# A change to a kernel

A Trainium2 kernel in Tile for eight cores. Each change is traced through the code before it is run; then its result is given, and at the end why.

## The inputs

From the reference program:

~~~python
D_MODEL = 1024
BATCH = 1
SEQ = 1024
DEPTH = 1
DEC_BATCH = 1
DEC_SEQ = 1024
PAST_LEN = 128
MIX_W = D_MODEL
POOL_W = MIX_W // 2
N_POOL = 4
POOL_GROUP = POOL_W // N_POOL
POOL_WINDOWS = (2, 4, 8, 16)
HEAD_DIM = 64
N_HEADS = (MIX_W - POOL_W) // HEAD_DIM
N_KV = 2
GROUP = N_HEADS // N_KV
Q_W = N_HEADS * HEAD_DIM
KV_W = N_KV * HEAD_DIM
IN_W = POOL_W + Q_W + 2 * KV_W
AX_DIM = HEAD_DIM // 2
ROPE_THETA = 10000.0
GRID_W = 64
Q_BLOCK = 128
D_FF = ((8 * D_MODEL // 3 + 255) // 256) * 256
PLE_DIM = 256
EPS = 1e-6
kernel_name = "hybrid_pool_gqa_axial_encoder"
_drawn_inputs = setup_float32
def setup_float32(seed: int = 0) -> dict:
    key = jax.random.key(0)
    ks = jax.random.split(key, 24)
    f32 = jnp.float32
    def nrm(k, shape, scale):
        return jax.random.normal(k, shape, f32) * scale
    def gain(k, shape):
        return 1.0 + 0.05 * jax.random.normal(k, shape, f32)
    return {
        "x_prompt": nrm(ks[0], (BATCH, SEQ, D_MODEL), 1.0),
        "x_sample": nrm(ks[1], (DEC_BATCH, DEC_SEQ, D_MODEL), 1.0),
        "p_prompt": nrm(ks[2], (DEPTH, BATCH, SEQ, PLE_DIM), 1.0),
        "p_sample": nrm(ks[3], (DEPTH, DEC_BATCH, DEC_SEQ, PLE_DIM), 1.0),
        "ln_mix_pre": gain(ks[4], (DEPTH, D_MODEL)),
        "ln_mix_post": gain(ks[5], (DEPTH, D_MODEL)),
        "w_in": nrm(ks[6], (DEPTH, D_MODEL, IN_W), D_MODEL ** -0.5),
        "pool_w": nrm(ks[7], (DEPTH, N_POOL, POOL_GROUP, POOL_GROUP), POOL_GROUP ** -0.5),
        "pool_scale": gain(ks[8], (DEPTH, POOL_W)),
        "q_norm": gain(ks[9], (DEPTH, HEAD_DIM)),
        "k_norm": gain(ks[10], (DEPTH, HEAD_DIM)),
        "w_out": nrm(ks[11], (DEPTH, MIX_W, D_MODEL), MIX_W ** -0.5),
        "ln_ffn_pre": gain(ks[12], (DEPTH, D_MODEL)),
        "ln_ffn_post": gain(ks[13], (DEPTH, D_MODEL)),
        "w_gate": nrm(ks[14], (DEPTH, D_MODEL, D_FF), D_MODEL ** -0.5),
        "w_up": nrm(ks[15], (DEPTH, D_MODEL, D_FF), D_MODEL ** -0.5),
        "w_down": nrm(ks[16], (DEPTH, D_FF, D_MODEL), D_FF ** -0.5),
        "w_ple_proj": nrm(ks[17], (DEPTH, PLE_DIM, D_MODEL), PLE_DIM ** -0.5),
        "w_ple_gate": nrm(ks[18], (DEPTH, D_MODEL, D_MODEL), D_MODEL ** -0.5),
        "b_ple_gate": nrm(ks[19], (DEPTH, D_MODEL), 0.02),
    }
def setup_float32(seed=0):
    import zlib
    import numpy as np
    out = dict(_drawn_inputs(seed))
    spreads = {}
    factors = {'q_norm': 8.0, 'k_norm': 8.0, 'b_ple_gate': 29.053}
    for name, (base, spread) in spreads.items():
        noise = np.random.default_rng([zlib.crc32(name.encode()), seed]).standard_normal(out[name].shape)
        drawn = base * np.exp(spread * noise) if base else spread * noise
        out[name] = __import__('jax').numpy.asarray(drawn.astype(out[name].dtype))
    for name, factor in factors.items():
        out[name] = (out[name] * factor).astype(out[name].dtype)
    return out
def setup_inputs():
    return {k: jnp.asarray(v).astype(jnp.bfloat16) for k, v in setup_float32(0).items()}
~~~

## The kernel

This version passes the check below. Parts that the changes do not touch are left out, as marked.

~~~python
import contextlib
import numpy as np
import concourse.bass as bass
import concourse.tile as tile
from concourse import mybir
from concourse.kernels.custom_comms.operand import DstId, remote_transfer
from concourse.libnrt import PhysicalAddress, get_dma_mask_from_physical, logical_to_physical_core_id
BF = mybir.dt.bfloat16
F16 = mybir.dt.float16
F32 = mybir.dt.float32
ALU = mybir.AluOpType
ACT = mybir.ActivationFunctionType
AX = mybir.AxisListType
_SHARD = ("core_a", "core_b", "hbm")
EPS = 1e-6
WINDOWS = (2, 4, 8, 16)
MSCALE = 256.0
# ... lines 18 to 22 left out
def _tables():
# ... lines 24 to 36 left out
    for g, w in enumerate(WINDOWS):
        lo = np.clip(t - w // 2, 0, 1023)
        hi = np.clip(t + (w - 1 - w // 2), 0, 1023)
# ... lines 40 to 46 left out
def kernel(tc, ins, outs):
# ... lines 48 to 52 left out
    ones_d = nc.inline_tensor(np.full((1, 4096), MSCALE, np.float16), name="ones_tab")
    id16_d = nc.inline_tensor(np.eye(128, dtype=np.float16), name="ident_tab")
    xs = [ins["x_prompt"], ins["x_sample"]]
    ps = [ins["p_prompt"], ins["p_sample"]]
    w_in, w_out = ins["w_in"][0], ins["w_out"][0]
    w_gate, w_up, w_down = ins["w_gate"][0], ins["w_up"][0], ins["w_down"][0]
    w_pg, w_pp = ins["w_ple_gate"][0], ins["w_ple_proj"][0]
    ET = mybir.EngineType
    pid = nc.partition_id()
    with contextlib.ExitStack() as stack, (
        tc.sbuf_pool(name="wr", bufs=8)) as wr, (
        tc.sbuf_pool(name="cst", bufs=1)) as cst, (
        tc.sbuf_pool(name="act", bufs=1)) as act, (
        tc.sbuf_pool(name="tmp", bufs=2)) as tmp, (
# ... lines 67 to 69 left out
        p1 = ph1.enter_context(tc.sbuf_pool(name="p1", bufs=1))
        def pbank(shape, dt=F32, tag="st", bufs=3):
            return ps_pool.tile(shape, dt, name="ps_" + tag, tag=tag, bufs=bufs)
        def pbig(shape, dt=F32):
            return ps_pool.tile(shape, dt, name="ps_s", tag="s", bufs=2)
        warm = cst.tile([128, 512], BF, name="warm")
        nc.vector.memset(warm[:], 0.0)
        wps = pbig([128, 2, 512])
        for i in range(9):
            nc.tensor.matmul(wps[:, 0, :], lhsT=warm[:, 0:128], rhs=warm[:], start=True, stop=True)
        nc.scalar.preload_act_table(ACT.Exp)
        x_sb = act.tile([128, 2, 1024], BF, name="x_sb")
        for t in range(2):
            nc.sync.dma_start(out=x_sb[:, t, :], in_=xs[t][0, bass.ds(pid * 128, 128), :])
        id16 = cst.tile([128, 128], F16, name="id16")
        nc.scalar.dma_start(out=id16[:], in_=id16_d[:, :])
        g8 = cst.tile([8, 2, 128], BF, name="g8")
        nc.scalar.dma_start(out=g8[:, 0, :], in_=ins["ln_mix_pre"][0].rearrange("(a b) -> a b", a=8))
        qkn = cst.tile([128, 2, 64], BF, name="qkn")
        nc.scalar.dma_start(out=qkn[:, 0, :], in_=ins["k_norm"][0].partition_broadcast(128))
        rope = cst.tile([128, 128], F32, name="rope")
        nc.scalar.dma_start(out=rope[:], in_=rope_d[bass.ds(pid * 128, 128), :])
        nc.scalar.dma_start(out=qkn[:, 1, :], in_=ins["q_norm"][0].partition_broadcast(128))
        xh_sb = tmp.tile([128, 1024], BF, name="xh_sb", tag="h", bufs=2)[0:32, :]
        why = "pid is in range(8)"
        left = nc.s_assert_within((pid > 0) * (pid * 128 - 8), 0, 1016, skip_runtime_bounds_check_because=why)
        right = nc.s_assert_within((pid < 7) * (pid * 128 + 128), 0, 1016, skip_runtime_bounds_check_because=why)
        for t in range(2):
            nc.gpsimd.dma_start(out=xh_sb[t * 16:t * 16 + 8, :], in_=xs[t][0, bass.ds(left, 8), :])
            nc.gpsimd.dma_start(out=xh_sb[t * 16 + 8:t * 16 + 16, :], in_=xs[t][0, bass.ds(right, 8), :])
        hmask = cst.tile([32, 1], F32, name="hmask")
        nc.gpsimd.dma_start(out=hmask[:], in_=mask_d[bass.ds(pid * 32, 32), :])
        def wtile(src, ncols, pool=None, bufs=None):
            pool = pool or wr
            t_ = pool.tile([128, 4096], BF, name="wr", tag="wr")
            v = t_[:, 0:src.shape[1] * ncols].rearrange("p (a n) -> p a n", n=ncols)
            d = nc.sync.dma_start(out=v, in_=src)
# ... lines 107 to 144 stand in the diff
            return tmp.tile([128, 2], F32, name="ss", tag="ss", bufs=6)
        def square(src, acc, parts=128):
# ... lines 147 to 153 stand in the diff
            v = vtile()
            nc.vector.tensor_scalar(out=v[:, 0:1], in0=ss[:, 0:1], scalar1=1.0 / 1024, scalar2=eps, op0=ALU.mult, op1=ALU.add)
            nc.vector.scalar_tensor_tensor(out=v[:, 1:2], in0=ss[:, 1:2], scalar=1.0 / 1024, in1=v[:, 0:1], op0=ALU.mult, op1=ALU.add)
            return v[:, 1:2]
        hT = p1.tile([128, 8, 2, 144], F16, name="hT")
        gT = cst.tile([128, 2, 8], F32, name="gT")
        def gain_T(i):
            pg8 = pbank([128, 8], BF, tag="o", bufs=1)
            nc.tensor.transpose(pg8[:], g8[:, i, :], idb[0:8, 0:8])
            nc.vector.tensor_copy(gT[:, i, :], pg8[:])
        def x_T(t):
            pt = pbank([128, 8, 128], BF)
            for k in range(8):
                nc.tensor.transpose(pt[:, k, :], x_sb[:, t, k * 128:(k + 1) * 128], idb[:])
            for hf in range(2):
                ks = slice(hf * 4, hf * 4 + 4)
                nc.vector.tensor_tensor(out=hT[:, ks, t, 8:136], in0=pt[:, ks, :], in1=gT[:, 0, ks].unsqueeze(2).to_broadcast([128, 4, 128]), op=ALU.mult)
        gain_T(0)
        ssx = sstile()
        for t in range(2):
            x_T(t)
            square(x_sb[:, t, :], ssx[:, t:t + 1])
        epsx = cst.tile([128, 2], F32, name="epsx")
        vx = vtile()[:, 0:2]
        nc.vector.tensor_scalar(out=vx, in0=ssx[:], scalar1=1.0 / 1024, scalar2=EPS, op0=ALU.mult, op1=ALU.add)
        nc.vector.tensor_scalar(out=epsx[:], in0=vx, scalar1=EPS, scalar2=None, op0=ALU.mult)
        rx = power(vx, n=2)
        def table(i, sc):
            C = cst.tile([128, 64], F32, name=f"C{i}")
            S = cst.tile([128, 64], F32, name=f"S{i}")
            gn = qkn[:, i, :]
            nc.vector.scalar_tensor_tensor(out=C[:], in0=gn, scalar=sc, in1=rope[:, 0:64], op0=ALU.mult, op1=ALU.mult)
            gp = gn.rearrange("p (i two) -> p i two", two=2)
            Sv = S[:].rearrange("p (i two) -> p i two", two=2)
            rv = rope[:, 64:128].rearrange("p (i two) -> p i two", two=2)
            for a in range(2):
                nc.vector.scalar_tensor_tensor(out=Sv[:, :, a], in0=gp[:, :, 1 - a], scalar=sc, in1=rv[:, :, a], op0=ALU.mult, op1=ALU.mult)
            return C, S
        def rope_square(src, na, nb):
            n = na * nb
            sq = tmp.tile([128, 512], F32, name="sq", tag="t2k", bufs=4)
            nc.scalar.activation(sq[:, 0:n * 64].rearrange("p (a b d) -> p a b d", a=na, d=64), src, ACT.Square)
            return sq
        def rope_norm(src, sq, na, nb, tab, eps_ap, out, eng):
            C, S = tab
            n = na * nb
            sh = [128, na, nb, 64]
            hsh = [128, na, nb, 32]
            V = nc.vector
            def v4(t_):
                return t_[:, 0:n * 64].rearrange("p (a b d) -> p a b d", a=na, d=64)
            def h4(ap, a):
                return ap.rearrange("p a b (i two) -> p a b i two", two=2)[:, :, :, :, a]
            ss = tmp.tile([128, 16], F32, name="ssh", tag="ssh", bufs=3)
            t1 = tmp.tile([128, 512], F32, name="t1", tag="t2k", bufs=4)
            t2 = tmp.tile([128, 512], F32, name="t2", tag="t2k", bufs=4)
# ... lines 210 to 235 stand in the diff
                nc.tensor.matmul(pkv[:, t, :], lhsT=hT[:, k, t, 8:136], rhs=wkv[:, k, :], start=(k == 0), stop=(k == 7))
        kro = tmp.tile([128, 2, 2, 64], F16, name="kro", tag="kro", bufs=1)
# ... lines 238 to 245 stand in the diff
        qaug = p1.tile([65, 2, 2, 2, 2, 128], F16, name="qaug")
        pqs = [None, None]
        def q_proj(t, k0, k1):
            if k0 == 0:
                pqs[t] = pbig([128, 2, 512])
            for k in range(k0, k1):
                nc.tensor.matmul(pqs[t][:, 0, :], lhsT=hT[:, k, t, 8:136], rhs=wq[:, k, :], start=(k == 0), stop=(k == 7))
        def q_view(t):
            return pqs[t][:, 0, :].rearrange("p (a h d) -> p a h d", a=1, d=64)
        def q_norm(t, sq, eng):
            qro = tmp.tile([128, 4, 2, 64], F16, name="qro", tag="qro", bufs=2)
            rope_norm(q_view(t), sq, 1, 8, tab_q, epsx[:, t:t + 1], qro[:].rearrange("p j g d -> p g j d"), eng)
            return qro
        def q_transpose(t, qro):
            pqt = pbank([128, 4, 128], F16)
            for j in range(4):
                nc.tensor.transpose(pqt[:, j, :], qro[:, j, :, :].rearrange("p g d -> p (g d)"), id16[:])
# ... lines 263 to 289 stand in the diff
            phv = ph[:].rearrange("p k (t s e) -> p k t s e", t=2, s=2)
# ... lines 291 to 308 stand in the diff
            nc.tensor.matmul(prb[:, 256:288], lhsT=ones[0:32, :], rhs=dg[0:32, 2, 0:32], start=True, stop=True)
            nc.scalar.copy(rb[:, :, 8:136], prb[:, 0:256].rearrange("p (t e) -> p t e", t=2))
# ... lines 311 to 329 stand in the diff
        w_out_r = w_out.rearrange("(ko p) n -> p ko n", p=128)
        wo = [wtile(w_out_r[:, 4 * i:4 * i + 4, :], 1024)[0] for i in range(2)]
# ... lines 332 to 338 stand in the diff
        wu_r = w_up.rearrange("(ko p) n -> p ko n", p=128)
        wgt, wut = [], []
        def load_gu(i, pg=None, pu=None):
            n = min(512, 2816 - 512 * i)
            wgt.append(wtile(wg_r[:, :, 512 * i:512 * i + n], n, pg)[0])
# ... lines 344 to 391 stand in the diff
                nc.tensor.matmul(pe[:], lhsT=pT[:, t, k, :], rhs=wpp[:, k, hf * 512:(hf + 1) * 512], start=(k == 0), stop=(k == 1))
            nc.scalar.mul(e_sb[:, t, hf * 512:(hf + 1) * 512], pe[:], 0.5)
        pmaxs = [tmp.tile([128, 2, 2, 2], F32, name=f"pmax{n}", tag="pmax", bufs=4) for n in range(4)]
        def s_unit(n, j2, c):
            t, h = n // 2, n % 2
# ... lines 397 to 403 stand in the diff
            mx = tmp.tile([128, 4], F32, name="mx", tag="mx", bufs=2)
            nc.vector.tensor_tensor(out=mx[:].rearrange("p (g j) -> p g j", g=2), in0=pmaxs[n][:, 0], in1=pmaxs[n][:, 1], op=ALU.max)
            negms[n] = tmp.tile([128, 4], F16, name="negm", tag="negm", bufs=2)
            nc.vector.tensor_scalar(out=negms[n][:], in0=mx[:], scalar1=-1.0 / MSCALE, scalar2=None, op0=ALU.mult)
        def m_row(n):
            t, h = n // 2, n % 2
            pm = pbank([128, 512])
            for i in range(4):
                nc.tensor.matmul(pm[64:65, i * 128:(i + 1) * 128], lhsT=negms[n][:, i:i + 1], rhs=id16[:], start=True, stop=True)
            nc.scalar.copy(qaug[64:65, t, h].rearrange("p g j k -> p (g j k)"), pm[64:65, :])
        attns = [tmp.tile([128, 2, 4, 64], BF, name=f"attn{t}", tag="attn", bufs=2) for t in range(2)]
        LAG = 2
        def attn_steps(n):
            t, h = n // 2, n % 2
            po = pbank([128, 4, 65], tag="o", bufs=1)
            pend = []
            def pv(kb, PT):
                for i in range(4):
                    nc.tensor.matmul(po[:, i, :], lhsT=PT[:, i, :], rhs=vaug[:, kb, t, i // 2, :], start=(kb == 0 and i == 0), stop=(kb == 7 and i == 3), skip_group_check=True)
# ... lines 423 to 429 stand in the diff
                if len(pend) > LAG:
                    pv(*pend.pop(0))
                yield
            for a_ in pend:
                pv(*a_)
            rs = tmp.tile([128, 4], F32, name="rs", tag="rs", bufs=2)
            nc.vector.reciprocal(rs[:].unsqueeze(2), po[:, :, 64:65])
            nc.vector.tensor_tensor(out=attns[t][:, :, 2 * h:2 * h + 2, :], in0=po[:, :, 0:64].rearrange("p (g j) d -> p g j d", g=2),
                                    in1=rs[:].rearrange("p (g j) -> p g j", g=2).unsqueeze(3).to_broadcast([128, 2, 2, 64]), op=ALU.mult)
        def attn_T(n):
            t, h = n // 2, n % 2
            pa = pbank([128, 2, 128], BF)
            for g in range(2):
                nc.tensor.transpose(pa[:, g, :], attns[t][:, g, 2 * h:2 * h + 2, :].rearrange("p j d -> p (j d)"), idb[:])
            for g in range(2):
                nc.scalar.copy(mixT[:, 4 + 2 * g + h, t, :], pa[:, g, :])
        def chain():
# ... lines 447 to 457 stand in the diff
            n = i // 4
            if i % 4 == 3:
                neg_max(n)
            if i % 4 == 0 and n:
# ... lines 462 to 475 stand in the diff
        def post_norm(src, ss, gain, base, out, eps):
            r = power(mean_eps(ss, eps))
            n = tmp.tile([128, 1024], F32, name="n", tag="n", bufs=1)
            for hf in range(2):
                sl = slice(hf * 512, hf * 512 + 512)
                nc.vector.scalar_tensor_tensor(out=n[:, sl], in0=src[:, hf, :], scalar=r, in1=gain[:, sl], op0=ALU.mult, op1=ALU.mult)
            nc.gpsimd.tensor_tensor(out=out[:, 0:512], in0=n[:, 0:512], in1=base[:, 0:512], op=ALU.add)
            nc.vector.tensor_tensor(out=out[:, 512:1024], in0=n[:, 512:1024], in1=base[:, 512:1024], op=ALU.add)
        pmx, pss = [None, None], [None, None]
        def w_out_steps(t):
            pmx[t] = pbig([128, 2, 512])
            pss[t] = sstile()
            for hf in range(2):
                for i, k in enumerate(KO):
                    nc.tensor.matmul(pmx[t][:, hf, :], lhsT=mixT[:, k, t, :], rhs=wo[k // 4][:, k % 4, hf * 512:(hf + 1) * 512], start=(i == 0), stop=(i == 7))
                    if i == 7:
                        square(pmx[t][:, hf, :], pss[t][:, hf:hf + 1])
                    yield
        hs = [None, None]
# ... lines 495 to 513 stand in the diff
            i, o = b // 4, (b % 4) * 128
            n = nt * 128
            for a, w in enumerate((wgt, wut)):
                for k in range(8):
                    nc.tensor.matmul(pg[:, a, 0:n], lhsT=w[i][:, k, o:o + 128], rhs=h2T[:, k, t0:t0 + nt, :].rearrange("p t e -> p (t e)"), start=(k == 0), stop=(k == 7))
            th = tmp.tile([128, 256], F32, name="th", tag="th", bufs=3)
            nc.scalar.activation(th[:, 0:n], pg[:, 0, 0:n], ACT.Tanh, scale=0.5)
# ... lines 521 to 556 stand in the diff
        for i in range(3, 5):
            load_gu(i, wr2, wr2)
        load_gu(5, wr2, wr)
        wd_r = w_down.rearrange("(ko p) n -> p ko n", p=128)
        wd = []
        for i in range(6):
            n = min(4, 22 - 4 * i)
            wd.append(wtile(wd_r[:, 4 * i:4 * i + n, :], 1024)[0])
        gains["ln_ffn_post"] = p2.tile([128, 1024], BF, name="ln_ffn_post")
# ... lines 566 to 572 stand in the diff
            ffn(b, 0, 2)
        x2 = p2.tile([128, 2, 1024], F32, name="x2")
        x2T = p2.tile([128, 8, 2, 128], BF, name="x2T")
        gath = [wr2.tile([128, 4096], BF, name="wr", tag="wr").rearrange("p (r f) -> p r f", r=8) for i in range(4)]
        xbs = [None, None]
        def down(t):
            pd = pbig([128, 2, 512])
            ss = sstile()
            for hf in range(2):
                for k in range(22):
                    nc.tensor.matmul(pd[:, hf, :], lhsT=aT[:, k, t, :], rhs=wd[k // 4][:, k % 4, hf * 512:(hf + 1) * 512], start=(k == 0), stop=(k == 21))
                square(pd[:, hf, :], ss[:, hf:hf + 1])
            post_norm(pd, ss, gains["ln_ffn_post"], x1[:, t, :], x2[:, t, :], 4 * EPS)
            xbs[t] = tmp.tile([128, 1024], BF, name="xb", tag="h", bufs=2)
            for hf in (1, 0):
                nc.scalar.copy(xbs[t][:, hf * 512:hf * 512 + 512], x2[:, t, hf * 512:hf * 512 + 512])
        def x2_T(t):
            pt = pbank([128, 8, 128], BF)
            for k in (4, 5, 6, 7, 0, 1, 2, 3):
                nc.tensor.transpose(pt[:, k, :], xbs[t][:, k * 128:(k + 1) * 128], idb[:])
            for hf in (1, 0):
                nc.vector.tensor_copy(x2T[:, hf * 4:hf * 4 + 4, t, :], pt[:, hf * 4:hf * 4 + 4, :])
# ... lines 595 to 597 left out
        with tc.collective(replica_groups=[list(range(8))], shared_outs=[gt[:] for gt in gath], sems=4) as cc:
            for t in range(2):
                if t == 1:
                    x2_T(1)
                for hf in range(2):
                    sl = slice(hf * 512, (hf + 1) * 512)
                    pgt = pbank([128, 512])
# ... lines 605 to 607 left out
                    sg = tmp.tile([128, 512], F32, name="sgm", tag="t2k", bufs=4)
                    nc.scalar.activation(sg[:], pgt[:], ACT.Tanh, scale=0.5)
                    m = tmp.tile([128, 512], F32, name="eg", tag="t2k", bufs=4)
                    nc.vector.scalar_tensor_tensor(out=m[:], in0=sg[:], scalar=1.0, in1=e_sb[:, t, sl], op0=ALU.add, op1=ALU.mult)
                    y = tmp.tile([128, 512], BF, name="y", tag="y", bufs=4)
                    nc.vector.tensor_tensor(out=y[:], in0=m[:], in1=x2[:, t, sl], op=ALU.add)
                    i = t * 2 + hf
                    cc.remote_dma_broadcast_einops(gath[i][:], y[:], remote_sem=cc.sems[i], repeat="R p f -> S p R f")
            for i in range(4):
                cc.wait_inc(cc.sems[i], 16, acquire=[gath[i][:]])
        for i in range(4):
            t, hf = i // 2, i % 2
            nc.sync.dma_start(out=outs[t][0, :, hf * 512:(hf + 1) * 512].rearrange("(r p) f -> p r f", p=128), in_=gath[i][:])
        stack.close()
~~~

## The check

Each version is built for the chip and then run in the instruction-level simulator with its race detector on. The run must end, and the outputs must be finite and agree with the reference within bounds. A version can fail by a data race, a semaphore race, a deadlock, NaN or inf, wrong values, a read of memory that it has not written, or a refusal by the build. The simulator fills memory that was never written with NaN and refuses most reads of bytes that still belong to an earlier tile. Tile gives a tile its slot at its first write; tiles of one tag take their slots in the order in which the code first writes them, while other ready work may be reordered; a deadlock over slots is found when the kernel is built.

## Change 1, to the kernel above

~~~diff
--- before.py
+++ after.py
@@ -107,38 +107,29 @@
             return v, d
         w_in_r = w_in.rearrange("(ko p) n -> p ko n", p=128)
         wkv, _ = wtile(w_in_r[:, :, 1024:1280], 256)
-        kaug = p1.tile([65, 2, 2, 1024], F16, name="kaug")
-        nc.sync.dma_start(out=kaug[64:65].rearrange("o g t k -> o (g t k)"), in_=ones_d[:, :])
+        kaug = p1.tile([65, 8, 2, 2, 128], F16, name="kaug")
+        nc.sync.dma_start(out=kaug[64:65].rearrange("o r g t k -> o (r g t k)"), in_=ones_d[:, :])
         icnt = p1.tile([128, 4, 128], F16, name="icnt")
         nc.sync.dma_start(out=icnt[:].rearrange("p a b -> p (a b)"), in_=cnt_d[bass.ds(pid, 1), :].flatten().partition_broadcast(128))
-        wq, _ = wtile(w_in_r[:, :, 512:1024], 512)
-        wu, _ = wtile(w_in_r[:, :, 0:512], 512)
+        wq = wr.tile([128, 4096], BF, name="wr", tag="wr").rearrange("p (a n) -> p a n", n=512)
+        for hf in range(2):
+            nc.sync.dma_start(out=wq[:, 4 * hf:4 * hf + 4, :], in_=w_in_r[:, 4 * hf:4 * hf + 4, 512:1024])
+        nc.sync.dma_start(out=g8[:, 1, :], in_=ins["ln_ffn_pre"][0].rearrange("(a b) -> a b", a=8))
         p_sb = p1.tile([128, 2, 256], BF, name="p_sb")
         for t in range(2):
             nc.sync.dma_start(out=p_sb[:, t, :], in_=ps[t][0, 0])
-        wpp, _ = wtile(w_pp.rearrange("(ko p) n -> p ko n", p=128), 1024)
+        wu, _ = wtile(w_in_r[:, :, 0:512], 512)
         ones = cst.tile([128, 128], F16, name="ones")
         nc.vector.memset(ones[:], 1.0)
         onesb = cst.tile([1, 128], BF, name="onesb")
         nc.vector.memset(onesb[:], 1.0)
-        mhalf = cst.tile([128, 4], F32, name="mhalf")
+        mhalf = cst.tile([128, 8], F32, name="mhalf")
         nc.vector.memset(mhalf[:], -0.5)
         vaug = p1.tile([128, 8, 2, 2, 65], BF, name="vaug")
-        nc.vector.memset(vaug[:, :, :, :, 64:65], 1.0)
+        mine_v = p1.tile([128, 2, 2, 65], BF, name="mine_v")
+        nc.vector.memset(mine_v[:, :, :, 64:65], 1.0)
         idb = cst.tile([128, 128], BF, name="idb")
         nc.vector.tensor_copy(idb[:], id16[:])
-        I32 = mybir.dt.int32
-        def newton_steps(v, n):
-            a = tmp.tile([128, 16], F32, name="nwa", tag="nwa", bufs=2)[:, 0:n]
-            y = tmp.tile([128, 16], F32, name="nwy", tag="nwy", bufs=4)[:, 0:n]
-            V = nc.vector
-            st = [lambda: V.tensor_scalar(out=a.bitcast(I32), in0=v.bitcast(I32), scalar1=1, scalar2=None, op0=ALU.logical_shift_right),
-                  lambda: V.tensor_scalar(out=y.bitcast(I32), in0=a.bitcast(I32), scalar1=-1.0, scalar2=float(0x5f3759df), op0=ALU.mult, op1=ALU.add)]
-            for _ in range(2):
-                st += [lambda: V.tensor_tensor(out=a, in0=y, in1=y, op=ALU.mult),
-                       lambda: V.scalar_tensor_tensor(out=a, in0=a, scalar=-0.5, in1=v, op0=ALU.mult, op1=ALU.mult),
-                       lambda: V.scalar_tensor_tensor(out=y, in0=a, scalar=1.5, in1=y, op0=ALU.add, op1=ALU.mult)]
-            return y, st
         def vtile():
             return tmp.tile([128, 16], F32, name="var", tag="var", bufs=4)
         def sstile():
@@ -147,7 +138,7 @@
             junk = tmp.tile([128, 1024], BF, name="junk", tag="junk", bufs=1)[0:parts, 0:src.free_size()]
             nc.scalar.activation(junk, src, ACT.Square, accum_out=acc)
         def power(v, parts=128, n=1):
-            r = tmp.tile([128, 2], F32, name="rstd", tag="rstd", bufs=6)[0:parts, 0:n]
+            r = tmp.tile([128, 8], F32, name="rstd", tag="rstd", bufs=6)[0:parts, 0:n]
             nc.gpsimd.tensor_tensor(out=r, in0=v, in1=mhalf[0:parts, 0:n], op=ALU.pow)
             return r
         def mean_eps(ss, eps):
@@ -210,26 +201,20 @@
             def bc(ap, shape):
                 return ap.unsqueeze(1).unsqueeze(1).to_broadcast(shape)
             S2 = S[:].rearrange("p (i two) -> p i two", two=2)
-            V.tensor_tensor(out=v4(t1), in0=src, in1=bc(C[:], sh), op=ALU.mult)
             V.tensor_reduce(out=ss[:, 0:n], in_=sq[:, 0:n * 64].rearrange("p (h d) -> p h d", d=64), axis=AX.X, op=ALU.add)
             v = vtile()
-            y, st = newton_steps(v[:, 0:n], n)
-            V.tensor_tensor(out=h4(v4(t2), 0), in0=h4(src, 1), in1=bc(S2[:, :, 0], hsh), op=ALU.mult)
             V.scalar_tensor_tensor(out=v[:, 0:n].rearrange("p (a b) -> p a b", a=na), in0=ss[:, 0:n].rearrange("p (a b) -> p a b", a=na),
                                    scalar=1.0 / 64, in1=eps_ap.unsqueeze(2).to_broadcast([128, na, nb]), op0=ALU.mult, op1=ALU.add)
-            V.tensor_tensor(out=h4(v4(t2), 1), in0=h4(src, 0), in1=bc(S2[:, :, 1], hsh), op=ALU.mult)
-            st[0]()
-            if eng is V:
-                eng.tensor_tensor(out=t1[:, 0:n * 64], in0=t1[:, 0:n * 64], in1=t2[:, 0:n * 64], op=ALU.add)
-                for f in st[1:]:
-                    f()
-            else:
-                for f in st[1:]:
-                    f()
-                eng.tensor_tensor(out=t1[:, 0:n * 64], in0=t1[:, 0:n * 64], in1=t2[:, 0:n * 64], op=ALU.add)
+            y = power(v[:, 0:n], n=n)
+            V.tensor_tensor(out=v4(t1), in0=src, in1=bc(C[:], sh), op=ALU.mult)
+            for a in range(2):
+                V.tensor_tensor(out=h4(v4(t2), a), in0=h4(src, 1 - a), in1=bc(S2[:, :, a], hsh), op=ALU.mult)
+            eng.tensor_tensor(out=t1[:, 0:n * 64], in0=t1[:, 0:n * 64], in1=t2[:, 0:n * 64], op=ALU.add)
             eng.tensor_tensor(out=out, in0=v4(t1), in1=y.rearrange("p (a b) -> p a b", a=na).unsqueeze(3).to_broadcast(sh), op=ALU.mult)
-        mine = p1.tile([128, 512], F16, name="mine")
-        every = p1.tile([128, 8, 512], F16, name="every")
+        tab_k = table(0, 1.0)
+        mine_k = p1.tile([128, 2, 128], F16, name="mine_k")
+        mine_ka = p1.tile([64, 2, 2, 128], F16, name="mine_ka")
+        every = p1.tile([128, 8, 2, 128], F16, name="every")
         pkv = pbank([128, 2, 256], tag="o", bufs=1)
         for t in range(2):
             for k in range(8):
@@ -238,8 +223,7 @@
         pk_src = pkv[:, :, 0:128].rearrange("p t (g d) -> p t g d", g=2)
         ksq = rope_square(pk_src, 2, 2)
         for t in range(2):
-            nc.scalar.activation(mine[:, 256 + t * 128:384 + t * 128].bitcast(BF), pkv[:, t, 128:256], ACT.Copy, scale=rx[:, t:t + 1])
-        tab_k = table(0, 1.0)
+            nc.scalar.activation(mine_v[:, t, :, 0:64], pkv[:, t, 128:256].rearrange("p (g d) -> p g d", g=2), ACT.Copy, scale=rx[:, t:t + 1])
         rope_norm(pk_src, ksq, 2, 2, tab_k, epsx[:], kro[:], nc.vector)
         tab_q = table(1, 0.125)
         qT = p1.tile([128, 2, 4, 128], F16, name="qT")
@@ -263,27 +247,32 @@
             nc.scalar.copy(qT[:, t, :, :], pqt[:])
             for g in range(2):
                 nc.vector.tensor_copy(qaug[0:64, t, :, g, :, :], qT[g * 64:(g + 1) * 64, t, :, :].rearrange("p (h j) k -> p h j k", h=2))
+        for i in range(3):
+            nc.tensor.matmul(wps[:, 0, :], lhsT=warm[:, 0:128], rhs=warm[:], start=True, stop=True)
         q_proj(0, 0, 8)
+        ssh = sstile()[0:32, 0:1]
+        square(xh_sb, ssh, 32)
         qsq0 = rope_square(q_view(0), 1, 8)
-        q_proj(1, 0, 4)
         pk = pbank([128, 2, 128], F16)
         for t in range(2):
             nc.tensor.transpose(pk[:, t, :], kro[:, t, :, :].rearrange("p g d -> p (g d)"), id16[:])
-        nc.vector.tensor_copy(mine[:, 0:256].rearrange("p (t d) -> p t d", t=2), pk[:])
+        pka = pbank([128, 2, 2, 128], F16)
+        for g in range(2):
+            for t in range(2):
+                nc.tensor.transpose(pka[0:64, g, t, :], kro[:, t, g, :], id16[:])
+        nc.vector.tensor_copy(mine_k[:], pk[:])
+        nc.scalar.copy(mine_ka[:], pka[0:64])
+        vh = vtile()[0:32, 0:1]
+        nc.vector.tensor_scalar(out=vh, in0=ssh, scalar1=1.0 / 1024, scalar2=EPS, op0=ALU.mult, op1=ALU.add)
         ue = p1.tile([128, 4, 288], F32, name="ue")
         rb = p1.tile([128, 2, 144], F32, name="rb")
-        ssh = sstile()[0:32, 0:1]
-        square(xh_sb, ssh, 32)
-        vh = vtile()[0:32, 0:1]
-        nc.vector.tensor_scalar(out=vh, in0=ssh, scalar1=1.0 / 1024, scalar2=EPS, op0=ALU.mult, op1=ALU.add)
-        with tc.collective(replica_groups=[list(range(8))], shared_outs=[every[:]], sems=1) as cc:
-            (recv,) = cc.sems
-            inc = cc.remote_dma_broadcast_einops(every[:], mine[:], remote_sem=recv, repeat="R p f -> S p R f")
+        GB = [list(range(8))]
+        with tc.collective(replica_groups=GB, shared_outs=[every[:], kaug[0:64], vaug[:]], sems=3) as cc:
+            inc = cc.remote_dma_broadcast_einops(every[:].rearrange("p r t k -> p r (t k)"), mine_k[:].rearrange("p t k -> p (t k)"), remote_sem=cc.sems[0], repeat="R p f -> S p R f")
+            inc = cc.remote_dma_broadcast_einops(kaug[0:64].rearrange("p r g t k -> p r (g t k)"), mine_ka[:].rearrange("p g t k -> p (g t k)"), remote_sem=cc.sems[1], repeat="R p f -> S p R f")
+            inc = cc.remote_dma_broadcast_einops(vaug[:].rearrange("p r t g d -> p r (t g d)"), mine_v[:].rearrange("p t g d -> p (t g d)"), remote_sem=cc.sems[2], repeat="R p f -> S p R f")
             trigger = cc.last_trigger
             rh = power(vh, 32)
-            q_proj(1, 4, 8)
-            qsq1 = rope_square(q_view(1), 1, 8)
-            q0 = q_norm(0, qsq0, nc.vector)
             ph = pbank([128, 8, 32], BF)
             for k in range(8):
                 nc.tensor.transpose(ph[:, k, :], xh_sb[:, k * 128:(k + 1) * 128], idb[0:32, 0:32])
@@ -291,18 +280,32 @@
             for t in range(2):
                 for s in range(2):
                     nc.vector.tensor_tensor(out=hT[:, :, t, s * 136:s * 136 + 8], in0=phv[:, :, t, s, :], in1=gT[:, 0, :].unsqueeze(2).to_broadcast([128, 8, 8]), op=ALU.mult)
+            q_proj(1, 0, 8)
+            q0 = q_norm(0, qsq0, nc.vector)
+            qsq1 = rope_square(q_view(1), 1, 8)
             rhm = tmp.tile([32, 1], F32, name="rhm", tag="rhm", bufs=1)
             nc.vector.tensor_tensor(out=rhm[:], in0=rh, in1=hmask[:], op=ALU.mult)
             dg = p1.tile([128, 3, 128], F16, name="dg")
             for t in range(2):
                 nc.vector.tensor_scalar(out=dg[:, t, :], in0=id16[:], scalar1=rx[:, t:t + 1], scalar2=None, op0=ALU.mult)
             nc.vector.tensor_scalar(out=dg[0:32, 2, 0:32], in0=id16[0:32, 0:32], scalar1=rhm[:], scalar2=None, op0=ALU.mult)
+            pT = p1.tile([128, 2, 2, 128], BF, name="pT")
+            ppt = pbank([128, 2, 2, 128], BF)
+            for t in range(2):
+                for k in range(2):
+                    nc.tensor.transpose(ppt[:, t, k, :], p_sb[:, t, k * 128:(k + 1) * 128], idb[:])
+            nc.scalar.copy(pT[:], ppt[:])
             def u_proj(g):
                 pu = pbank([128, 288])
                 for k in range(8):
                     nc.tensor.matmul(pu[:], lhsT=wu[:, k, g * 128:(g + 1) * 128], rhs=hT[:, k, :, :].rearrange("p t e -> p (t e)"), start=(k == 0), stop=(k == 7))
                 nc.scalar.copy(ue[:, g, :], pu[:])
+            def u_scale(g):
+                nc.gpsimd.tensor_tensor(out=ue[:, g, :], in0=ue[:, g, :], in1=rb[:].rearrange("p t e -> p (t e)"), op=ALU.mult)
             u_proj(0)
+            gain_T(1)
+            u_proj(1)
+            q_transpose(0, q0)
             prb = pbank([128, 288], tag="o", bufs=1)
             for t in range(2):
                 nc.tensor.matmul(prb[:, t * 128:(t + 1) * 128], lhsT=ones[:], rhs=dg[:, t, :], start=True, stop=True)
@@ -311,19 +314,15 @@
             prh = prb[:, 256:288].rearrange("p (t s e) -> p t s e", t=2, s=2)
             for s in range(2):
                 nc.scalar.copy(rb[:, :, s * 136:s * 136 + 8], prh[:, :, s, :])
-            q_transpose(0, q0)
-            u_proj(1)
             q1 = q_norm(1, qsq1, nc.gpsimd)
-            for g in range(2):
-                nc.gpsimd.tensor_tensor(out=ue[:, g, :], in0=ue[:, g, :], in1=rb[:].rearrange("p t e -> p (t e)"), op=ALU.mult)
-            u_proj(2)
-            q_transpose(1, q1)
-            u_proj(3)
-            for g in range(2, 4):
-                nc.gpsimd.tensor_tensor(out=ue[:, g, :], in0=ue[:, g, :], in1=rb[:].rearrange("p t e -> p (t e)"), op=ALU.mult)
-            cc.wait_inc(recv, inc, acquire=[every[:]])
+            u_scale(0)
+            u_scale(1)
+            cc.wait_inc(cc.sems[0], inc, acquire=[every[:]])
+            cc.wait_inc(cc.sems[1], inc, acquire=[kaug[0:64]])
+            cc.wait_inc(cc.sems[2], inc, acquire=[vaug[:]])
         poolw = p1.tile([128, 4, 128], BF, name="poolw")
-        first = nc.sync.dma_start(out=poolw[:], in_=ins["pool_w"][0].rearrange("g c d -> c g d"))
+        wpp, first = wtile(w_pp.rearrange("(ko p) n -> p ko n", p=128), 1024)
+        nc.sync.dma_start(out=poolw[:], in_=ins["pool_w"][0].rearrange("g c d -> c g d"))
         tc.add_manual_dep(first.ins, trigger.ins.name, mybir.DependencyInfo(mybir.DependencyClass.Sync, mybir.DependencyReason.DATA), reason="the exchange goes first")
         pscale = p1.tile([128, 512], BF, name="pscale")
         nc.sync.dma_start(out=pscale[:], in_=ins["pool_scale"][0].partition_broadcast(128))
@@ -332,7 +331,6 @@
         gains = {}
         gains["ln_mix_post"] = cst.tile([128, 1024], BF, name="ln_mix_post")
         nc.sync.dma_start(out=gains["ln_mix_post"][:], in_=ins["ln_mix_post"][0].partition_broadcast(128))
-        nc.sync.dma_start(out=g8[:, 1, :], in_=ins["ln_ffn_pre"][0].rearrange("(a b) -> a b", a=8))
         bple = cst.tile([1, 1024], BF, name="bple")
         nc.sync.dma_start(out=bple[:], in_=ins["b_ple_gate"][0:1, :])
         wg_r = w_gate.rearrange("(ko p) n -> p ko n", p=128)
@@ -344,48 +342,34 @@
             wut.append(wtile(wu_r[:, :, 512 * i:512 * i + n], n, pu)[0])
         for i in range(3):
             load_gu(i)
-        def kaug_fill(t, eng):
-            for g in range(2):
-                eng(kaug[0:64, g, t, :].rearrange("p (r k) -> p r k", r=8), every[g * 64:(g + 1) * 64, :, t * 128:(t + 1) * 128])
-        def vaug_fill(t, eng):
-            eng(vaug[:, :, t, :, 0:64], every[:, :, 256 + t * 128:256 + (t + 1) * 128].bitcast(BF).rearrange("p r (g d) -> p r g d", g=2))
         mixT = act.tile([128, 8, 2, 128], BF, name="mixT")
         mT = p1.tile([128, 4, 2, 128], BF, name="mT")
-        uev = ue[:].rearrange("p g (t e) -> p g t e", t=2)
-        prev = uev
-        for g in range(4):
-            w = WINDOWS[g]
-            sh = max(1, w // 4)
-            lo, hi = w // 2, 144 - (w // 2 - 1)
-            a = p1.tile([128, 4, 2, 144], F32, name="a", tag="a", bufs=2)
-            src = prev if g == 0 else prev[:, 1:5 - g]
-            if g == 0:
-                i0, i1 = src[:, :, :, lo - 1:hi - 1], src[:, :, :, lo:hi]
-            else:
-                i0, i1 = src[:, :, :, lo - sh:hi - sh], src[:, :, :, lo + sh:hi + sh]
-            for t in range(2):
-                nc.gpsimd.tensor_tensor(out=a[:, 0:4 - g, t, lo:hi], in0=i0[:, :, t], in1=i1[:, :, t], op=ALU.add)
-            md = tmp.tile([128, 2, 128], F32, name="md", tag="md", bufs=2)
-            nc.gpsimd.tensor_tensor(out=md[:], in0=a[:, 0, :, 8:136], in1=icnt[:, g:g + 1, :].to_broadcast([128, 2, 128]), op=ALU.mult)
-            nc.gpsimd.tensor_tensor(out=mT[:, g, :, :], in0=md[:], in1=uev[:, g, :, 8:136], op=ALU.subtract)
-            prev = a
-            if g == 1:
-                kaug_fill(1, nc.gpsimd.tensor_copy)
-                vaug_fill(1, nc.gpsimd.tensor_copy)
+        def mixer():
+            uev = ue[:].rearrange("p g (t e) -> p g t e", t=2)
+            prev = uev
+            for g in range(4):
+                w = WINDOWS[g]
+                sh = max(1, w // 4)
+                lo, hi = w // 2, 144 - (w // 2 - 1)
+                a = p1.tile([128, 4, 2, 144], F32, name="a", tag="a", bufs=2)
+                src = prev if g == 0 else prev[:, 1:5 - g]
+                if g == 0:
+                    i0, i1 = src[:, :, :, lo - 1:hi - 1], src[:, :, :, lo:hi]
+                else:
+                    i0, i1 = src[:, :, :, lo - sh:hi - sh], src[:, :, :, lo + sh:hi + sh]
+                for t in range(2):
+                    nc.gpsimd.tensor_tensor(out=a[:, 0:4 - g, t, lo:hi], in0=i0[:, :, t], in1=i1[:, :, t], op=ALU.add)
+                md = tmp.tile([128, 2, 128], F32, name="md", tag="md", bufs=2)
+                nc.gpsimd.tensor_tensor(out=md[:], in0=a[:, 0, :, 8:136], in1=icnt[:, g:g + 1, :].to_broadcast([128, 2, 128]), op=ALU.mult)
+                nc.gpsimd.tensor_tensor(out=mT[:, g, :, :], in0=md[:], in1=uev[:, g, :, 8:136], op=ALU.subtract)
+                prev = a
+            nc.gpsimd.tensor_tensor(out=poolw[:], in0=poolw[:], in1=pscale[:].rearrange("p (g d) -> p g d", g=4), op=ALU.mult)
         poolws = poolw
-        nc.gpsimd.tensor_tensor(out=poolws[:], in0=poolw[:], in1=pscale[:].rearrange("p (g d) -> p g d", g=4), op=ALU.mult)
         def pool_out(g):
             py = pbank([128, 2, 128])
             nc.tensor.matmul(py[:], lhsT=poolws[:, g, :], rhs=mT[:, g, :, :], start=True, stop=True)
             nc.scalar.copy(mixT[:, g, :, :], py[:])
-        pT = p1.tile([128, 2, 2, 128], BF, name="pT")
         e_sb = act.tile([128, 2, 1024], BF, name="e_sb")
-        def p_transpose():
-            ppt = pbank([128, 2, 2, 128], BF)
-            for t in range(2):
-                for k in range(2):
-                    nc.tensor.transpose(ppt[:, t, k, :], p_sb[:, t, k * 128:(k + 1) * 128], idb[:])
-            nc.scalar.copy(pT[:], ppt[:])
         def e_proj(t, hf):
             pe = pbank([128, 512])
             for k in range(2):
@@ -397,7 +381,7 @@
             sp = pbig([128, 2, 512])
             for g in range(2):
                 nc.tensor.matmul(sp[:, g, :], lhsT=qT[g * 64:(g + 1) * 64, t, 2 * h + j2, :],
-                                 rhs=every[g * 64:(g + 1) * 64, 4 * c:4 * c + 4, t * 128:(t + 1) * 128], start=True, stop=True)
+                                 rhs=every[g * 64:(g + 1) * 64, 4 * c:4 * c + 4, t, :], start=True, stop=True)
             nc.vector.tensor_reduce(out=pmaxs[n][:, c, :, j2], in_=sp[:], axis=AX.X, op=ALU.max)
         negms = [None] * 4
         def neg_max(n):
@@ -423,7 +407,7 @@
             for kb in range(8):
                 st = pbank([128, 2, 256])
                 for g in range(2):
-                    nc.tensor.matmul(st[:, g, :], lhsT=kaug[0:65, g, t, kb * 128:(kb + 1) * 128], rhs=qaug[0:65, t, h, g].rearrange("p j k -> p (j k)"), start=True, stop=True)
+                    nc.tensor.matmul(st[:, g, :], lhsT=kaug[0:65, kb, g, t, :], rhs=qaug[0:65, t, h, g].rearrange("p j k -> p (j k)"), start=True, stop=True)
                 PT = p1.tile([128, 4, 128], BF, name="PT", tag="PT", bufs=6)
                 nc.scalar.activation(PT[:].rearrange("p j k -> p (j k)"), st[:].rearrange("p g k -> p (g k)"), ACT.Exp)
                 pend.append((kb, PT))
@@ -447,11 +431,9 @@
             for n in range(4):
                 yield from attn_steps(n)
         units = [(n, j2, c) for n in range(4) for j2 in range(2) for c in range(2)]
-        kaug_fill(0, nc.scalar.copy)
-        vaug_fill(0, nc.scalar.copy)
-        fill = {0: p_transpose}
+        fill = {0: lambda: u_proj(2), 1: lambda: u_proj(3), 2: lambda: q_transpose(1, q1)}
         for i in range(4):
-            fill[i + 1] = lambda i=i: e_proj(i // 2, i % 2)
+            fill[i + 3] = lambda i=i: e_proj(i // 2, i % 2)
         at = chain()
         for i, u in enumerate(units):
             s_unit(*u)
@@ -462,14 +444,17 @@
                 m_row(n - 1)
             if i in fill:
                 fill[i]()
+            if i == 1:
+                u_scale(2)
+                u_scale(3)
+                mixer()
             if i >= 6:
                 next(at)
                 next(at)
-            if i in (11, 15):
-                attn_T(i // 4 - 2)
-            if i >= 10 and i < 14:
-                pool_out(i - 10)
-        gain_T_done = False
+            if i == 14:
+                attn_T(0)
+            if i == 15:
+                attn_T(1)
         x1 = act.tile([128, 2, 1024], F32, name="x1")
         h2T = act.tile([128, 8, 2, 128], F16, name="h2T")
         KO = (0, 1, 2, 3, 4, 6, 5, 7)
@@ -495,19 +480,22 @@
         def mid_norm(t):
             post_norm(pmx[t], pss[t], gains["ln_mix_post"], x_sb[:, t, :], x1[:, t, :], EPS)
             ss = sstile()
+            yield
             for hf in (1, 0):
                 square(x1[:, t, hf * 512:hf * 512 + 512], ss[:, hf:hf + 1])
             r = power(mean_eps(ss, EPS))
             hs[t] = tmp.tile([128, 1024], F16, name="h", tag="h", bufs=2)
+            yield
             nc.vector.tensor_scalar(out=hs[t][:, 0:512], in0=x1[:, t, 0:512], scalar1=r, scalar2=None, op0=ALU.mult)
-            nc.scalar.activation(hs[t][:, 512:1024], x1[:, t, 512:1024], ACT.Copy, scale=r)
+            nc.vector.tensor_scalar(out=hs[t][:, 512:1024], in0=x1[:, t, 512:1024], scalar1=r, scalar2=None, op0=ALU.mult)
+            yield
         def h2_T(t):
             pt = pbank([128, 8, 128], F16)
             for k in range(8):
                 nc.tensor.transpose(pt[:, k, :], hs[t][:, k * 128:(k + 1) * 128], id16[:])
-            for hf in range(2):
-                ks = slice(hf * 4, hf * 4 + 4)
-                nc.vector.tensor_tensor(out=h2T[:, ks, t, :], in0=pt[:, ks, :], in1=gT[:, 1, ks].unsqueeze(2).to_broadcast([128, 4, 128]), op=ALU.mult)
+            nc.vector.tensor_tensor(out=h2T[:, 0:4, t, :], in0=pt[:, 0:4, :], in1=gT[:, 1, 0:4].unsqueeze(2).to_broadcast([128, 4, 128]), op=ALU.mult)
+            for k in range(4, 8):
+                nc.scalar.activation(h2T[:, k, t, :], pt[:, k, :], ACT.Copy, scale=gT[:, 1, k:k + 1])
         aT = act.tile([128, 22, 2, 128], BF, name="aT")
         def ffn(b, t0, nt):
             pg = pbank([128, 2, 256])
@@ -521,36 +509,45 @@
             sg = tmp.tile([128, 256], F32, name="sg", tag="sg", bufs=3)
             nc.vector.scalar_tensor_tensor(out=sg[:, 0:n], in0=th[:, 0:n], scalar=1.0, in1=pg[:, 0, 0:n], op0=ALU.add, op1=ALU.mult)
             nc.vector.tensor_tensor(out=aT[:, b, t0:t0 + nt, :].rearrange("p t e -> p (t e)"), in0=pg[:, 1, 0:n], in1=sg[:, 0:n], op=ALU.mult)
-        w0 = w_out_steps(0)
-        wdone = False
-        i = 0
-        while True:
+        def steps(it, n):
+            for _ in range(n):
+                next(it, None)
+        w0, w1 = w_out_steps(0), w_out_steps(1)
+        m0, m1 = mid_norm(0), mid_norm(1)
+        for g in range(4):
+            pool_out(g)
+        for g in range(4):
+            next(at)
+            if g == 0:
+                m_row(3)
+            steps(w0, 2)
+        for i in range(4):
             if i == 1:
-                m_row(3)
-            tiles_left = next(at, "end") != "end"
-            for _ in range(2):
-                if not wdone and next(w0, "end") == "end":
-                    wdone = True
-                    mid_norm(0)
-            i += 1
-            if i == 5:
                 attn_T(2)
-            if not tiles_left:
-                break
+            next(at)
+            steps(w0, 2)
+        next(m0)
+        for i in range(4):
+            next(at)
+            if i > 1:
+                steps(w1, 1)
+        for _ in at:
+            pass
+        next(m0)
+        steps(w1, 4)
+        next(m0)
         attn_T(3)
-        gain_T(1)
-        for _ in w_out_steps(1):
-            pass
+        steps(w1, 6)
         h2_T(0)
-        early = 12
-        b0 = 0
-        for b in range(2):
-            ffn(b0, 0, 1)
-            b0 += 1
-        mid_norm(1)
-        while b0 < early:
-            ffn(b0, 0, 1)
-            b0 += 1
+        steps(w1, 4)
+        early = 8
+        for b in range(early):
+            ffn(b, 0, 1)
+            if b in (0, 2, 4):
+                next(m1)
+            if b == 6:
+                h2_T(1)
+        b0 = early
         ph1.close()
         p2 = stack.enter_context(tc.sbuf_pool(name="p2", bufs=1, reuse_waits="tile"))
         wr2 = stack.enter_context(tc.sbuf_pool(name="wr2", bufs=5, reuse_waits="tile"))
@@ -566,7 +563,6 @@
         nc.sync.dma_start(out=gains["ln_ffn_post"][:], in_=ins["ln_ffn_post"][0].partition_broadcast(128))
         wpg_r = w_pg.rearrange("(ko p) n -> p ko n", p=128)
         wpg = [wtile(wpg_r[:, 4 * i:4 * i + 4, :], 1024)[0] for i in range(2)]
-        h2_T(1)
         for b in range(b0):
             ffn(b, 1, 1)
         for b in range(b0, 22):
~~~

### Trace

1. The hunks in order.
   - Setup: `kaug` becomes [65,8,2,2,128]. `wq` arrives in two DMAs, the second half of `g8` loads early, `wpp` moves later, and `mhalf` becomes [128,8]. `mine_v` takes over the memset, and `newton_steps` goes.
   - `power`: `rstd` becomes [128,8].
   - `rope_norm`: uses `power`. `mine` is replaced by `mine_k`, `mine_ka` and `mine_v`, and `every` becomes [128,8,2,128].
   - Exchange: three broadcasts on three semaphores. Three `wps` matmuls are added and `pka` is new.
   - Collective body: `pT`, `gain_T(1)` and `u_scale` move in, and three waits end it.
   - After it: the fills go, `mixer()` is deferred, and `s_unit` and `attn_steps` are reindexed.
   - Tail: `mid_norm` becomes a generator, `h2_T` uses ScalarE for half, and the w_out, attention and FFN interleave is rewritten.

2. Layout of the exchanged keys. `mine_k` copies `pk`, whose partition is g*64+d, with free dims (t,k). `every[p,r,t,k]` receives 8 blocks of 256, and `rhs=every[g*64:(g+1)*64, 4*c:4*c+4, t, :]` is [64,4,128], or 512 columns. For c=1 it reads ranks 4 to 7. `pka[0:64, g, t, :]` is the transpose of `kro[:, t, g, :]` ([128,64] to [64,128]), so `mine_ka` is (d; g,t,k). It lands in `kaug[0:64]` as (r,g,t,k), and the reader `kaug[0:65, kb, g, t, :]` takes rank kb. Row 64 has 8*2*2*128 = 4096 elements, the size of `ones_d`. The layouts agree.

3. Values. Who writes the ones column of `vaug` now that its memset is gone? `nc.vector.memset(mine_v[:, :, :, 64:65], 1.0)` writes it at the source, the activation writes columns 0:64 scaled by `rx`, and the broadcast carries all 2*2*65 = 260 elements per rank. `vaug[:, kb, t, i // 2, :]` reads (r,t,g,d) in that order, so every byte is written.

4. Semaphores. `inc` is assigned three times, and the last value serves all three waits. Does it differ with shape? Each broadcast has its own semaphore, `cc.sems[0..2]`, and the same eight senders. The final collective waits for 16 on transfers of another shape, and a DMA semaphore moves in 16s whatever the shape by the Trainium skill's DMA page. Partition counts 128 and 64 both divide by 16. No semaphore is shared between the three broadcasts. The printed lines show no mismatch.

5. Could a peer's write meet a local one? `vaug` and `kaug[0:64]` have no local writer left; the row-64 DMA touches only partition 64. `every` has none either. Readers come after `cc.wait_inc(..., acquire=...)`, each naming its buffer. Closed.

6. `power` for heads. n is 4 for k and 8 for q; `mhalf[0:parts, 0:n]` and `rstd` both reach 8. The operands are SBUF fp32, legal on GpSimd. The `rstd` order is rx, k, rh, q0, q1, then the post-norm r, and the seventh tile takes a slot that an earlier one has freed. The last read of `rx` is in `dg`, well before that. `var` with 4 slots runs vx, k, vh, q0, q1; vx is done after `rx` and `epsx`. The `t2k` order is ksq, t1, t2, qsq0, t1, t2, qsq1, t1, t2, and each reuse waits on something already earlier in the code. `eng` as GpSimd touches only t1, t2, y and qro, never PSUM.

7. PSUM. The tags take st 3, o 1 and s 2x2 banks, 8 in all. The extra `wps` matmuls come before `pqs[0]` (slot 1) and `pqs[1]`, which takes the slot of `wps` after its last write. Nothing reads `wps`, and `warm` is set. Tag o runs gain_T(0), pkv, gain_T(1), prb, po; pkv's readers (ksq, rope_norm for k, mine_v) precede gain_T(1). In `h2_T`, VectorE and ScalarE read one bank of `pt`. The Trainium skill's PSUM page makes simultaneous access a collision, but both belong to one tile, so they are ordered as a same-bank pair.

8. `wr` slots. The order is wkv, wq, wu, wpp, wo0, wo1, g0, u0, then g1 on wkv, u1 on wq, g2 on wu, u2 on wpp. g2 waits for `u_proj(3)` at unit 1, and u2 waits for the last `e_proj` at unit 6. Do those need a later sync DMA? `wu`, `p_sb`, `wpp`, `poolw` and `pscale` are all issued ahead. `first` waits on the trigger, whose sources need only wkv, wq and earlier loads. The tail is wut5 on wo0, wd0 on wo1, wd1 to wd5 on g0, u0, g1, u1, g2, wpg on u2 and wut5. wd4 on u1 needs `ffn(4..7,1,1)`, whose `h2_T(1)` is at b=6. No cycle.

9. Unit loop. `fill` is 0: u_proj(2), 1: u_proj(3), 2: q_transpose(1), 3 to 6: e_proj. At i=1, `u_scale(2)`, `u_scale(3)` and `mixer()` follow both projections, with u_scale(0) and u_scale(1) earlier. s_unit for t=1 starts at i=8, after fill[2]. Chain steps begin at i=6, two per unit. Step 9 (i=10) ends n=0 and starts n=1, after m_row(1) at i=8. Step 17 (i=14) starts n=2, after m_row(2) at i=12. attn_T(0) at i=14 and attn_T(1) at i=15 follow the tails at steps 9 and 17.

10. Tail. Steps 21 to 24 come in the first loop with m_row(3) at g=0. Step 25 ends n=2 and starts n=3. attn_T(2) follows at i=1. Step 32 is kb=7 and step 33 the n=3 tail, before attn_T(3). `w0` gets 8+8 = 16 steps; KO's 4,6,5,7 come from attn_T(0) and attn_T(1), already issued, and `pool_out` precedes. `w1` gets 2+4+6+4 = 16: the first six are k=0,1,2,3,4,6, needing only attn_T(2); k=5 and 7 come after attn_T(3). The 16th step performs its square before yielding.

11. Does `mid_norm` run whole? m0 is advanced three times after w0 finishes, and its third writes `hs[0]` before `h2_T(0)`. m1 is advanced at b=0, 2 and 4 after w1's 16 steps; `h2_T(1)` follows at b=6. `gT[:, 1]` comes from gain_T(1), whose `g8[:, 1, :]` load is issued early, and is fp32 [128,1], legal as an ACT scale. Early FFN blocks 0 to 7 use weights 0 and 1; `ffn(b, 1, 1)` covers the same range(b0), b0=8.

12. Lifetimes and space. p1 tiles (`pT`, `mT`, `PT`, `kaug`) are last read before `ph1.close()`. `every` halves from 8192 to 4096 bytes per partition, while the new `mine_*` tiles total 2056 against 1024, so p1 shrinks. `wpp` now comes after the collective, and its first reader is fill[3].

13. No fault appears. The riskiest new access is the broadcast into `kaug[0:64]`, a partial tile on 64 partitions, with the reused `inc`. It is closed by `cc.wait_inc(cc.sems[1], inc, acquire=[kaug[0:64]])` on its own semaphore. The forecast is a pass, with some doubt left for how the collective treats that partial tile.

Verdict before the run: it passes the check (chance of passing: 83 in 100).

### Result

The version passed the check.

## Why change 1 passed

A near version deadlocked:

~~~text
concourse.bass_interp.DeadlockException: Deadlock detected!
Tile ps_o_941 (needed by I-942, InstMatmult from kernel.py::152) is waiting for a slot of tag 'o' of pool 'ps' (bufs=1); all of that tag's slots are held by ps_o_886.
If the tiles on a line above must be live at the same time, raise bufs= for their tag or give some of them another tag.
Core 0, ins I-943, InstTensorCopy from kernel.py::153 deadlocked waiting for instruction I-942, InstMatmult from kernel.py::152 to complete in instruction I-943
Core 0, ins I-945, InstMatmult from kernel.py::409 deadlocked waiting for instruction I-942, InstMatmult from kernel.py::152 to start in instruction I-945
[cut]
~~~

From that version to this one:

~~~diff
--- before.py
+++ after.py
@@ -115,4 +115,5 @@
         for hf in range(2):
             nc.sync.dma_start(out=wq[:, 4 * hf:4 * hf + 4, :], in_=w_in_r[:, 4 * hf:4 * hf + 4, 512:1024])
+        nc.sync.dma_start(out=g8[:, 1, :], in_=ins["ln_ffn_pre"][0].rearrange("(a b) -> a b", a=8))
         p_sb = p1.tile([128, 2, 256], BF, name="p_sb")
         for t in range(2):
@@ -303,4 +304,5 @@
                 nc.gpsimd.tensor_tensor(out=ue[:, g, :], in0=ue[:, g, :], in1=rb[:].rearrange("p t e -> p (t e)"), op=ALU.mult)
             u_proj(0)
+            gain_T(1)
             u_proj(1)
             q_transpose(0, q0)
@@ -330,5 +332,4 @@
         gains["ln_mix_post"] = cst.tile([128, 1024], BF, name="ln_mix_post")
         nc.sync.dma_start(out=gains["ln_mix_post"][:], in_=ins["ln_mix_post"][0].partition_broadcast(128))
-        nc.sync.dma_start(out=g8[:, 1, :], in_=ins["ln_ffn_pre"][0].rearrange("(a b) -> a b", a=8))
         bple = cst.tile([1, 1024], BF, name="bple")
         nc.sync.dma_start(out=bple[:], in_=ins["b_ple_gate"][0:1, :])
@@ -516,4 +517,5 @@
         for g in range(4):
             pool_out(g)
+        for g in range(4):
             next(at)
             if g == 0:
@@ -526,5 +528,4 @@
             steps(w0, 2)
         next(m0)
-        gain_T(1)
         for i in range(4):
             next(at)
~~~

The near version broke at tag `o` of the PSUM pool, which has `bufs=1`. It serves `gain_T`, `pkv`, `prb` and `po`, so each tile must be finished before the code writes the next.

The passing version calls `gain_T(1)` between `u_proj(0)` and `u_proj(1)`. `pkv`'s readers (`ksq`, `mine_v`, the k `rope_norm`) stand earlier, and `prb` and every `po` stand later. The early `g8[:, 1, :]` load goes with the move: with the load in its old place, the transpose would precede the write of its input (not run).

The near version called it after `next(m0)`, once 28 chain steps had run. Step 25 opens n=3. With `LAG = 2`, its first `pv` comes at step 27 and the second at step 28, so `po` held the slot with six `pv` calls and its readers still to come. The message names ps_o_941 waiting on ps_o_886. Counted from the hunk headers, line 152 of the near version is the transpose in `gain_T` and line 153 its copy, so these are I-942 and I-943. Line 409 is the score matmul of `attn_steps`, so I-945 is a later score matmul, stuck behind I-942 on TensorE, and `po` could never finish. The diff also moves the `pool_out` calls ahead of the chain steps, but they take tag `st`. The rule is in the message: a slot frees only when its tile is done. The kernel before the change was safe because it called `gain_T(1)` after `attn_T(3)`.

On a chip. No chip run of this version is shown, and a pass in the simulator leaves that open.

The trace in hindsight. The forecast was right. Step 7 decides it: its order "gain_T(0), pkv, gain_T(1), prb, po" is correct, and it says that `pkv`'s readers come first. It does not test `gain_T(1)` against an open `po`, the hazard that the near run shows.

Step 4 is false in "a DMA semaphore moves in 16s whatever the shape": for a push, each sender adds 2 to a receiver's `remote_sem`, and eight senders make 16. Step 1 is loose in saying that `u_scale` moves into the collective body: the scaling of `ue` by `rb` stood there before, and the change moves groups 2 and 3 out of it.

The riskiest access in step 13, the broadcast into `kaug[0:64]`, is not where the near version broke. The run settles its doubt about the partial tile, and the use of one `inc` for three waits.

The chain steps, `w0` and `w1` counts, `wr` slots and 2056 bytes recount correctly.

To carry over. When a change moves a call that takes a PSUM tile from a tag with `bufs=1`, check that no generator-driven tile of that tag is half finished at that point, and that the call's input load stands earlier in the code.
